# A change to a kernel

A Trainium2 kernel in Tile. Each change is traced through the code before it is run; then its result is given, and at the end why.

## The inputs

From the reference program:

~~~python
D_MODEL = 1024
BATCH = 1
SEQ = 512
DEPTH = 1
CHUNK = 64
CONV_WIDTH = D_MODEL
CONV_K = 31
LRU_WIDTH = D_MODEL
LRU_HEADS = 8
LRU_HEAD_DIM = LRU_WIDTH // LRU_HEADS
LRU_CONV_K = 4
LRU_C = 8.0
N_BRANCH = 2
N_EXPERTS = 32
TOP_K = 4
D_EXPERT = D_MODEL
SWIGLU_LIMIT = 7.0
SWIGLU_ALPHA = 1.702
MOE_BLOCK = 128
LN_EPS = 1e-5
DEEPNORM_ALPHA = (2.0 * DEPTH) ** 0.25
DEEPNORM_BETA = (8.0 * DEPTH) ** -0.25
IN_COLS = 2 * CONV_WIDTH + 2 * LRU_WIDTH + N_BRANCH * D_MODEL
kernel_name = 'hybrid_conv_rglru_moe_block'
_first_inputs = setup_inputs
~~~

The reference program's inputs, by name, type and shape:

~~~text
x: float32 [1, 512, 1024]
c: float32 [1, 1024]
w_ada: float32 [1, 1024, 6144]
b_ada: float32 [1, 6144]
w_in: float32 [1, 1024, 6144]
b_in: float32 [1, 6144]
w_cv_dw: float32 [1, 31, 1024]
b_cv_dw: float32 [1, 1024]
ln_cv_g: float32 [1, 1024]
ln_cv_b: float32 [1, 1024]
w_cv_out: float32 [1, 1024, 1024]
w_lru_conv: float32 [1, 4, 1024]
b_lru_conv: float32 [1, 1024]
w_lru_a: float32 [1, 8, 128, 128]
b_lru_a: float32 [1, 1024]
w_lru_x: float32 [1, 8, 128, 128]
b_lru_x: float32 [1, 1024]
lru_lambda: float32 [1, 1024]
w_lru_out: float32 [1, 1024, 1024]
w_o: float32 [1, 1024, 1024]
b_o: float32 [1, 1024]
ln1_g: float32 [1, 1024]
ln1_b: float32 [1, 1024]
w_router: float32 [1, 1024, 32]
b_router: float32 [1, 32]
w_up: float32 [1, 32, 1024, 2048]
b_up: float32 [1, 32, 2048]
w_down: float32 [1, 32, 1024, 1024]
b_down: float32 [1, 32, 1024]
ln2_g: float32 [1, 1024]
ln2_b: float32 [1, 1024]
~~~

## The kernel

This version passes the check below. Parts that the changes do not touch are left out, as marked.

~~~python
from contextlib import ExitStack
import concourse.bass as bass
import concourse.tile as tile
from concourse import mybir
from concourse._compat import with_exitstack
FT = mybir.dt.float32
FR = mybir.dt.float32r
BF = mybir.dt.bfloat16
I32 = mybir.dt.int32
U32 = mybir.dt.uint32
AF = mybir.ActivationFunctionType
OP = mybir.AluOpType
ET = mybir.EngineType
D = 1024
S = 512
P = 128
NT = S // P
KD = D // P
E = 32
TOPK = 4
CK = 31
LK = 4
EPS = 1e-5
ALPHA = 2.0 ** 0.25
UNIT = 256
NU = 39
NC40 = 40
R_RAW = 5
POOL_AT = 1536
PC = {}
# ... lines 31 to 35 left out
NPC = _n
ROWS = {"c": 0, "b_o": 1, "ln1_g": 2, "ln1_b": 3, "ln2_g": 4, "ln2_b": 5}
def bcast(ap, off, n, parts=P):
    return bass.AP(tensor=ap.tensor, offset=ap.offset + off, ap=[[0, parts], [1, n]])
@with_exitstack
def tile_hybrid_block(ctx, tc, A, out, dbg=None):
    nc = tc.nc
    V, SC, G, PE, SP = nc.vector, nc.scalar, nc.gpsimd, nc.tensor, nc.sync
    dbg = dbg or {}
    const = ctx.enter_context(tc.tile_pool(name="const", bufs=1))
    dram = ctx.enter_context(tc.tile_pool(name="dram", bufs=1, space=bass.MemoryType.DRAM))
    u2_d = dram.tile([S, D], FT, name="u2_d")
    h_d = dram.tile([S, D], FT, name="h_d")
    y_d = dram.tile([TOPK * S, D], FT, name="y_d")
    pc = const.tile([P, NPC], FT, name="pc")
    SP.dma_start(pc, A["pcols"])
    ident = const.tile([P, P], FT, name="ident")
    ones = const.tile([P, P], FT, name="ones")
    V.memset(ones, 1.0)
    jp = const.tile([P, P], I32, name="jp")
    G.iota(jp, pattern=[[1, P]], base=0, channel_multiplier=-1)
    V.tensor_scalar(ident, jp, 0.0, None, op0=OP.is_equal)
    eps = const.tile([P, 1], FT, name="eps")
    V.memset(eps, EPS)
    mod = const.tile([P, 48], FT, name="mod")
    def pcol(name, i, n=1):
        return pc[:, PC[name] + i:PC[name] + i + n]
    R = {}
    mixer(ctx, tc, A, const, dram, pc, pcol, ident, ones, eps, mod, u2_d, h_d, jp, R, dbg)
    experts(tc, A, const, ident, R, u2_d, y_d)
    final(tc, A, const, ident, eps, mod, h_d, y_d, out)
def mixer(ctx, tc, A, const, dram, pc, pcol, ident, ones, eps, mod, u2_d, h_d, jp, R, dbg):
    nc = tc.nc
    V, SC, G, PE, SP = nc.vector, nc.scalar, nc.gpsimd, nc.tensor, nc.sync
    st = ExitStack()
    main = st.enter_context(tc.tile_pool(name="main", bufs=1))
    mmp = st.enter_context(tc.tile_pool(name="mmp", bufs=5, space=bass.MemoryType.PSUM))
    trp = st.enter_context(tc.tile_pool(name="trp", bufs=2, space=bass.MemoryType.PSUM))
    cst = ExitStack()
    cvp = cst.enter_context(tc.tile_pool(name="cvp", bufs=1))
    def h8(name, dt=FT):
        return main.tile([P, 2048], dt, name=name, tag="h8", bufs=10)
    def t2(name, dt=FT):
        tag, n = {"pr": ("pr", 2), "sg": ("sg", 3), "gb": ("sg", 3), "m": ("sg", 3), "yh": ("yo", 3), "yo": ("yo", 3),
                  "gx": ("yo", 3)}.get(name, ("t2", 2))
        return cvp.tile([P, 512], dt, name=name, tag=tag, bufs=n)
    def cvslot(name):
        return cvp.tile([P, CK - 1 + S], FT, name=name, tag="cv", bufs=10)
    def psum():
        return mmp.tile([P, 512], FT, name="mm")
    late = iter([("ada", i) for i in range(8, 24)])
    def lates(n):
        return [x for _, x in zip(range(n), late)]
# ... lines 89 to 104 left out
    lwh = main.tile([P, 2048], FR, name="lwh", tag="lw", bufs=2)
    lwl = main.tile([P, 2048], FR, name="lwl", tag="lw", bufs=2)
    loaded = [0]
    def load_to(n):
        while loaded[0] < min(n, len(seq)):
            kind, i = seq[loaded[0]]
            t = main.tile([P, 2048], FT, name="raw", tag="raw", bufs=3)
            d = t if kind != "ada" else t.rearrange("p (a k) -> p a k", a=2)
            SP.dma_start(d, src[kind](i))
            raws[kind, i] = t
            loaded[0] += 1
    def split(kind, i, hi=None, lo=None):
        if (kind, i) in splits:
            return
        n = at[kind, i]
        load_to(n + 1)
        raw = raws.pop((kind, i))
        if kind == "lru":
            hi, lo = lwh, lwl
        hi = hi if hi is not None else main.tile([P, 2048], FR, name="whi", tag="whi", bufs=2)
        lo = lo if lo is not None else main.tile([P, 2048], FR, name="wlo", tag="wlo", bufs=2)
        SC.copy(hi, raw)
        c = 2048 if kind == "lo" or kind == "in" and (i < 8 or i >= 20) else POOL_AT
        V.tensor_sub(lo[:, :c], raw[:, :c], hi[:, :c])
        if c < 2048:
            G.tensor_sub(lo[:, c:], raw[:, c:], hi[:, c:])
        splits[kind, i] = (hi, lo)
        follow(n)
    def follow(n):
        load_to(n + 4)
        while n + 1 < len(seq) and seq[n + 1][0] == "ada" and seq[n + 1][1] >= 8:
            n += 1
            ada_late(seq[n][1])
            load_to(n + 4)
    def ada(i):
        n = at["ada", i]
        load_to(n + 1)
        w = raws.pop(("ada", i))
        for a in range(2):
            j = 2 * i + a
            wj = w[:, a * D:(a + 1) * D]
            V.scalar_tensor_tensor(wj, wj, 1.0, cs, op0=OP.mult, op1=OP.mult, accum_out=mod[:, j:j + 1])
        load_to(n + 4)
    def ada_late(i):
        w = raws.pop(("ada", i))
        v = w.rearrange("p (a k) -> p a k", a=2)
        G.tensor_mul(v, v, cs[:, None, :].to_broadcast([P, 2, D]))
        for a in range(2):
            wj = w[:, a * D:(a + 1) * D]
            SC.activation(wj, wj, AF.Identity, accum_out=mod[:, 2 * i + a:2 * i + a + 1])
    def mm3(ps, w, x, start, stop):
        (wh, wl), (xh, xl) = w, x
        PE.matmul(ps, wh, xh, start=start, stop=False)
        PE.matmul(ps, wh, xl, start=False, stop=False)
        PE.matmul(ps, wl, xh, start=False, stop=stop)
    def cols(kind, i, j, mv):
        hi, lo = splits[kind, i]
        hi, lo = hi.rearrange("p (k n) -> p k n", k=KD), lo.rearrange("p (k n) -> p k n", k=KD)
        ps = psum()
        c = slice(j * P, (j + 1) * P)
        for k in range(KD):
            (mh, ml) = mv[k // 4]
            mh, ml = mh.rearrange("p (k n) -> p k n", k=4), ml.rearrange("p (k n) -> p k n", k=4)
            mm3(ps, (hi[:, k, c], lo[:, k, c]), (mh[:, k % 4], ml[:, k % 4]), k == 0, k == KD - 1)
        return ps
    cs = cvp.tile([P, D], FT, name="cs")
# ... lines 171 to 178 left out
    def norm_stats(x, name):
        bn = const.tile([P, 2, 6], FT, name="bn" + name)
        for a in range(2):
            V.bn_stats(bn[:, a, :], x[:, a * 512:(a + 1) * 512])
        mv = const.tile([P, 4], FT, name="mv" + name)
        V.bn_aggr(mv[:, 0:2], bn.rearrange("p a b -> p (a b)"))
        SC.activation(mv[:, 2:3], mv[:, 1:2], AF.Sqrt, bias=eps)
        V.reciprocal(mv[:, 2:3], mv[:, 2:3])
        V.scalar_tensor_tensor(mv[:, 3:4], mv[:, 0:1], -1.0, mv[:, 2:3], op0=OP.mult, op1=OP.mult)
        return mv[:, 2:3], mv[:, 3:4]
    for T in range(NT):
        x = xs[T // 2][:, (T % 2) * D:(T % 2 + 1) * D]
        r, nb = norm_stats(x, f"x{T}")
        SC.activation(x, x, AF.Identity, bias=nb, scale=r)
    uT = [(h8(f"uh{i}", FR), h8(f"ul{i}", FR)) for i in range(2)]
    def uturn(k):
        V.tensor_add(mod[:, k:k + 1], mod[:, k:k + 1], pcol("b_ada", k))
        V.tensor_scalar(mod[:, 8 + k:9 + k], mod[:, 8 + k:9 + k], pcol("b_ada", 8 + k), 1.0, op0=OP.add, op1=OP.add)
        pt = trp.tile([P, 512], FT, name="tr")
        for T in range(NT):
            PE.transpose(pt[:, T * P:(T + 1) * P], xs[T // 2][:, (T % 2) * D + k * P:(T % 2) * D + (k + 1) * P], ident)
        u = t2("u")
        SC.activation(u, pt, AF.Identity, bias=mod[:, k:k + 1], scale=mod[:, 8 + k:9 + k])
        c = slice((k % 4) * 512, (k % 4 + 1) * 512)
        V.tensor_copy(uT[k // 4][0][:, c], u)
# ... lines 204 to 213 left out
    s8 = const.tile([P, 8], FT, name="s8")
    softplus_neg8(nc, const, s8, pcol("lam", 0, 8))
    ns8 = const.tile([P, 8], FT, name="ns8")
# ... lines 217 to 219 left out
    def ahead(kind, i):
        split(kind, i)
        if (kind, i) in nxt and nxt[kind, i][0] not in ("o",):
            split(*nxt[kind, i])
    qd, qp = [], []
    def run(q, n):
        while n and q:
            f = next(q[0], None)
            if f is None:
                q.pop(0)
                continue
            f()
            n -= 1
    yl = {}
    lrug = {}
    def lru_in(g, q=()):
        yb = h8(f"yb{g}")
        for c in (2 * g, 2 * g + 1):
            run(q, 4)
            ahead("in", 8 + c)
            for j in range(2):
# ... lines 241 to 246 left out
                SC.activation(y, zp[:, LK - 1:LK - 1 + S], AF.Identity, bias=pcol("b_lc", t),
                              scale=pcol("w_lc", t * LK + LK - 1))
                for k in range(LK - 1):
                    V.scalar_tensor_tensor(y, zp[:, k:k + S], pcol("w_lc", t * LK + k), y, op0=OP.mult, op1=OP.add)
        lrug[g] = [yb]
    def lru_gate(g, q=()):
        lg = h8(f"lg{g}")
        for c in (2 * g, 2 * g + 1):
            run(q, 4)
            ahead("in", 12 + c)
            for j in range(2):
                t = 2 * c + j
                ps = cols("in", 12 + c, j, uT)
                SC.activation(lg[:, (t % 4) * 512:(t % 4 + 1) * 512], ps, AF.Identity, bias=pcol("b_in", 24 + t))
        lrug[g].append(lg)
# ... lines 262 to 279 left out
    def lru_act(g):
        yb, lg, ga, a = lrug[g]
        for i in range(4):
            t, c = 4 * g + i, slice(i * 512, (i + 1) * 512)
            SC.activation(a[:, c], ga[:, c], AF.Exp, scale=s8[:, t:t + 1])
        for i in range(4):
            t, c = 4 * g + i, slice(i * 512, (i + 1) * 512)
            SC.activation(ga[:, c], ga[:, c], AF.Tanh, scale=ns8[:, t:t + 1])
            q = t2("a2")
            SC.activation(q, a[:, c], AF.Square)
# ... lines 290 to 295 left out
        def head(i):
            t, c = 4 * g + i, slice(i * 512, (i + 1) * 512)
            V.tensor_mul(yb[:, c], yb[:, c], ga[:, c])
            V.tensor_tensor_scan(ga[:, c], a[:, c], yb[:, c], 0.0, op0=OP.mult, op1=OP.add)
            if "lru" in dbg:
                SP.dma_start(dbg["lru"][t * P:(t + 1) * P, :], ga[:, c])
            V.tensor_mul(lg[:, c], ga[:, c], lg[:, c])
        def cut(i):
            if i == 0:
                yl[g] = (h8(f"ylh{g}", FR), h8(f"yll{g}", FR))
            c = slice(i * 512, (i + 1) * 512)
            SC.copy(yl[g][0][:, c], lg[:, c])
            V.tensor_sub(yl[g][1][:, c], lg[:, c], yl[g][0][:, c])
# ... lines 309 to 314 left out
    def conv_ops_dve(t):
        def first():
            acc[t] = cvslot(f"acc{t}")
            SC.activation(acc[t][:, :S], ya[t][:, CK - 1:], AF.Identity, bias=pcol("b_dw", t),
                          scale=pcol("w_dw", t * CK + CK - 1))
        yield first
        for k in range(CK - 1):
            yield lambda k=k: V.scalar_tensor_tensor(acc[t][:, :S], ya[t][:, k:k + S], pcol("w_dw", t * CK + k),
                                                     acc[t][:, :S], op0=OP.mult, op1=OP.add)
    def conv_ops_pool(t):
        def first():
            acc[t] = cvslot(f"acc{t}")
            SC.activation(acc[t][:, :S], ya[t][:, CK - 1:], AF.Identity, bias=pcol("b_dw", t),
                          scale=pcol("w_dw", t * CK + CK - 1))
        yield first
        def tap(k):
            pr = t2("pr")
            SC.activation(pr, ya[t][:, k:k + S], AF.Copy, scale=pcol("w_dw", t * CK + k))
            G.tensor_add(acc[t][:, :S], acc[t][:, :S], pr)
        for k in range(CK - 1):
            yield lambda k=k: tap(k)
    sg = {}
    def cv_gate(c):
        ahead("in", 4 + c)
        for j in range(2):
            ps = cols("in", 4 + c, j, uT)
            sg[2 * c + j] = t2("sg")
            SC.activation(sg[2 * c + j], ps, AF.Sigmoid, bias=pcol("b_in", 8 + 2 * c + j))
    def cv_val(c):
        ahead("in", c)
        for j in range(2):
            t = 2 * c + j
            ps = cols("in", c, j, uT)
            ya[t] = cvslot(f"ya{t}")
            V.memset(ya[t][:, :CK - 1], 0.0)
            V.scalar_tensor_tensor(ya[t][:, CK - 1:], ps, pcol("b_in", t), sg[t], op0=OP.add, op1=OP.mult)
            if t in dve_t:
                qd.append(conv_ops_dve(t))
            else:
                qp.append(conv_ops_pool(t))
# ... lines 355 to 372 left out
    def merge_a(c):
        ahead("in", 16 + c)
        for j in range(2):
            t = 2 * c + j
            if t % 4 == 0:
                gam[t // 4] = h8(f"ga_{t // 4}")
            ps = cols("in", 16 + c, j, uT)
            SC.activation(gam[t // 4][:, (t % 4) * 512:(t % 4 + 1) * 512], ps, AF.Sigmoid, bias=pcol("b_in", 32 + t))
# ... lines 381 to 417 left out
        PE.matmul(ps, ones, sq, start=t == 0, stop=t == 7)
    rs = t2("rs")
    SC.activation(rs, ps, AF.Sqrt, bias=eps, scale=1.0 / D)
    V.reciprocal(rs, rs)
    merge_a(3)
    cvx = [(h8(f"cvh{i}", FR), h8(f"cvl{i}", FR)) for i in range(2)]
    for t in range(8):
        V.tensor_mul(acc[t][:, :S], acc[t][:, :S], rs)
        SC.activation(acc[t][:, :S], acc[t][:, :S], AF.Silu, bias=pcol("lncv_b", t), scale=pcol("lncv_g", t))
        c = slice((t % 4) * 512, (t % 4 + 1) * 512)
        SC.copy(cvx[t // 4][0][:, c], acc[t][:, :S])
# ... lines 429 to 458 left out
    hp = hst.enter_context(tc.tile_pool(name="hp", bufs=1))
    R.update(router(tc, A, const, hp, ident, jp, dbg))
    rA, rB = h8("rA"), h8("rB")
    rC = main.tile([P, 2048], FT, name="rC", tag="raw", bufs=3)
    g1, gb, l1g, l1b = rA[:, :D], rA[:, D:], rB[:, :D], rB[:, D:]
    sc2, sh2 = rC[:, :D], rC[:, D:]
    def row_of(dst, j0):
        for a in range(2):
            pt = trp.tile([P, 512], FT, name="tr")
            for j in range(4):
                PE.transpose(pt[:, j * P:(j + 1) * P], mod[:, j0 + 4 * a + j:j0 + 4 * a + j + 1].to_broadcast([P, P]),
                             ident)
            SC.copy(dst[:, a * 512:(a + 1) * 512], pt)
    SP.dma_start(l1g, bcast(A["rows"], ROWS["ln1_g"] * D, D))
# ... lines 473 to 475 left out
    for T in range(NT):
        if T % 2 == 0:
            x2 = main.tile([P, 2048], FT, name="x2", tag="lw", bufs=2)
# ... lines 479 to 485 left out
    def hproj(T):
        x = xt[T]
        SC.activation(x, x, AF.Copy, scale=ALPHA)
        G.tensor_add(x, x, gb)
        t = hp.tile([P, D], FT, name="t", tag="t", bufs=2)
# ... lines 491 to 501 left out
    def hnorm(T, t):
        V.tensor_add(t, t, xt[T])
        r, nb = norm_stats(t, f"h{T}")
        SC.activation(t, t, AF.Identity, bias=nb, scale=r)
        V.tensor_mul(t, t, l1g)
        h = hp.tile([P, D], FT, name="h", tag="h", bufs=2)
        (V if T > 1 else G).tensor_add(h, t, l1b)
        SP.dma_start(h_d[T * P:(T + 1) * P, :], h)
        if "h" in dbg:
            SP.dma_start(dbg["h"][T * P:(T + 1) * P, :], h)
        r, nb = norm_stats(h, f"u{T}")
        SC.activation(t, h, AF.Identity, bias=nb, scale=r)
        V.tensor_mul(t, t, sc2)
        (V if T > 1 else G).tensor_add(t, t, sh2)
        SP.dma_start(u2_d[T * P:(T + 1) * P, :], t)
        if "u2" in dbg:
            SP.dma_start(dbg["u2"][T * P:(T + 1) * P, :], t)
        uu = hp.tile([P, D], FT, name="uu")
        for a in range(2):
            pt = trp.tile([P, 512], FT, name="tr")
            for j in range(4):
                k = 4 * a + j
                PE.transpose(pt[:, j * P:(j + 1) * P], t[:, k * P:(k + 1) * P], ident)
            SC.copy(uu[:, a * 512:(a + 1) * 512], pt)
        ps = trp.tile([P, E], FT, name="lg", tag="lg", bufs=1)
        for k in range(KD):
            PE.matmul(ps, uu[:, k * P:(k + 1) * P], R["wr"][:, k * E:(k + 1) * E], start=k == 0, stop=k == KD - 1)
        R["topk"](T, ps)
    ts = [hproj(0)]
    for T in range(NT):
        if T + 1 < NT:
            ts.append(hproj(T + 1))
        hnorm(T, ts[T])
    R["plan"](psum, trp, R)
    hst.close()
    st.close()
def router(tc, A, keep, const, ident, jp, dbg):
    nc = tc.nc
    V, SC, G, PE, SP = nc.vector, nc.scalar, nc.gpsimd, nc.tensor, nc.sync
    R = {}
    wr = const.tile([P, KD * E], FT, name="wr")
    SP.dma_start(wr, A["w_router"].rearrange("p k e -> p (k e)"))
    br = const.tile([P, E], FT, name="br")
    SP.dma_start(br, bcast(A["b_router"], 0, E))
    ones_b = const.tile([P, P], BF, name="ones_b")
    V.memset(ones_b, 1.0)
    tri_b = const.tile([P, P], BF, name="tri_b")
    V.tensor_scalar(tri_b, jp, 0.0, None, op0=OP.is_gt)
    it = const.tile([P, UNIT], I32, name="it")
    G.iota(it, pattern=[[1, UNIT]], base=1, channel_multiplier=0)
    slot1 = keep.tile([P, UNIT], FT, name="slot1")
    V.tensor_copy(slot1, it)
    num = const.tile([P, NC40], FT, name="num")
    V.tensor_scalar(num, slot1[:, :NC40], -1.0, None, op0=OP.add)
    pi = const.tile([P, 1], I32, name="pi")
    G.iota(pi, pattern=[[1, 1]], base=0, channel_multiplier=1)
    pf = const.tile([P, 1], FT, name="pf")
    V.tensor_copy(pf, pi)
    vid = const.tile([P, 1], FT, name="vid")
    V.tensor_scalar(vid, pf, 32.0, -32.0, op0=OP.is_ge, op1=OP.mult)
    V.tensor_add(vid, vid, pf)
    tok = const.tile([P, NT], FT, name="tok")
    for T in range(NT):
        V.tensor_scalar(tok[:, T:T + 1], pf, float(P * T - TOPK * S), None, op0=OP.add)
    aux = keep.tile([P, NT, NC40, 3], FT, name="aux")
    V.tensor_scalar(aux[:, :, :, 0], tok[:, :, None].to_broadcast([P, NT, NC40]), float(TOPK * S - S), None, op0=OP.add)
    off = keep.tile([P, 2], FT, name="off")
    V.memset(off[:, 0:1], float(S))
    V.memset(off[:, 1:2], float(TOPK * S))
    kp = const.tile([P, TOPK, E], FT, name="kp")
    for k in range(TOPK):
        V.memset(kp[:, k, :], float(k))
    selA = const.tile([P, 64], FT, name="selA")
    selB = const.tile([P, 64], FT, name="selB")
    for sel, a, b, v in ((selA, 0, 64, 0), (selA, 64, 96, -64), (selA, 96, 128, -96),
                         (selB, 64, 96, -32), (selB, 96, 128, -64)):
        V.tensor_scalar(sel[a:b], jp[a:b, :64], float(v), None, op0=OP.is_equal)
    C = const.tile([P, 4 * NC40], FT, name="C")
    V.memset(C, -1.0)
    for a, b, c in ((0, 64, 0), (64, 96, 1), (64, 96, 3), (96, 128, 2), (96, 128, 3)):
        V.tensor_copy(C[a:b, c * NC40:(c + 1) * NC40], num[a:b])
    w64 = const.tile([P, 64], FT, name="w64")
    V.tensor_scalar(w64, slot1[:, :64], -1.0, 64.0, op0=OP.mult, op1=OP.add)
    X = const.tile([P, NT, P], FT, name="X")
    M = const.tile([P, NT, E], BF, name="M")
    m8 = const.tile([P, NT, 8], FT, name="m8")
    oh = const.tile([P, NT, TOPK, E], FT, name="oh")
    ow = const.tile([P, NT, TOPK, E], FT, name="ow")
    def topk(T, ps):
        lg = const.tile([P, E], FT, name=f"lg{T}")
        ix = const.tile([P, 8], FT, name=f"ix{T}")
        iu = const.tile([P, 8], U32, name=f"iu{T}")
        V.tensor_add(lg, ps, br)
        if "logits" in dbg:
            SP.dma_start(dbg["logits"][T * P:(T + 1) * P, :], lg)
        V.max(m8[:, T], lg)
        V.max_index(iu, m8[:, T], lg)
        V.tensor_copy(ix, iu)
        V.tensor_tensor(oh[:, T], num[:, None, :E].to_broadcast([P, TOPK, E]), ix[:, :TOPK, None].to_broadcast([P, TOPK, E]),
                        op=OP.is_equal)
        with nc.allow_low_precision("a sum of zeros and one 1"):
            V.reduce_sum(M[:, T, :], oh[:, T].rearrange("p k e -> p e k"), axis=mybir.AxisListType.X)
    def weights():
        w = const.tile([P, NT, TOPK], FT, name="w4")
        sm = const.tile([P, NT], FT, name="s4")
        V.tensor_sub(w, m8[:, :, :TOPK], m8[:, :, 0:1].to_broadcast([P, NT, TOPK]))
        SC.activation(w, w, AF.Exp)
        V.reduce_sum(sm, w, axis=mybir.AxisListType.X)
        V.reciprocal(sm, sm)
        V.tensor_mul(w, w, sm[:, :, None].to_broadcast([P, NT, TOPK]))
        v, x = (o.rearrange("p t k e -> p (t k) e") for o in (oh, ow))
        V.tensor_mul(x, v, w.rearrange("p t k -> p (t k)")[:, :, None].to_broadcast([P, NT * TOPK, E]))
        V.reduce_sum(X[:, :, 64:96], ow.rearrange("p t k e -> p t e k"), axis=mybir.AxisListType.X)
        for T in range(NT):
            V.tensor_mul(ow[:, T], oh[:, T], kp)
        V.reduce_sum(X[:, :, 96:128], ow.rearrange("p t k e -> p t e k"), axis=mybir.AxisListType.X)
    def plan(psum, trp, R):
        pp = psum()
        for T in range(NT):
            for U in range(T):
                PE.matmul(pp[:, T * E:(T + 1) * E], ones_b, M[:, U, :], start=U == 0, stop=False)
            PE.matmul(pp[:, T * E:(T + 1) * E], tri_b, M[:, T, :], start=T == 0, stop=True)
        pt = psum()
        for T in range(NT):
            PE.matmul(pt[:, :E], ones_b, M[:, T, :], start=T == 0, stop=T == NT - 1)
        cnt = const.tile([P, 64], FT, name="cnt")
        key = const.tile([P, 64], FT, name="key")
        V.tensor_scalar(cnt[:, :E], pt[:, :E], float(UNIT), None, op0=OP.min)
        V.tensor_scalar(cnt[:, E:], pt[:, :E], -float(UNIT), 0.0, op0=OP.add, op1=OP.max)
        V.scalar_tensor_tensor(key, cnt, 64.0, w64, op0=OP.mult, op1=OP.add)
        junk = const.tile([P, 64], FT, name="junk64")
        kc = const.tile([P, 2], FT, name="kc")
        rk = const.tile([P, 2], FT, name="rk")
        one64 = const.tile([P, 64], FT, name="one64")
        V.memset(one64, 1.0)
        for i, sel, a in ((0, selA, 0), (1, selB, 64)):
            V.scalar_tensor_tensor(junk[a:], key[a:], 1.0, sel[a:], op0=OP.mult, op1=OP.mult, accum_out=kc[a:, i:i + 1])
            V.scalar_tensor_tensor(junk[a:], key[a:], kc[a:, i:i + 1], one64[a:], op0=OP.is_gt, op1=OP.mult,
                                   accum_out=rk[a:, i:i + 1])
        P2 = const.tile([P, 4 * NC40], FT, name="P2")
        V.tensor_scalar(P2, C, rk[:, 0:1], None, op0=OP.is_equal)
        V.scalar_tensor_tensor(P2[64:], C[64:], rk[64:, 1:2], P2[64:], op0=OP.is_equal, op1=OP.add)
        pe = psum()
        PE.matmul(pe[0:1, :NC40], vid[0:64], P2[0:64, :NC40], start=True, stop=True)
        eid = keep.tile([1, NC40], I32, name="eid")
        V.tensor_copy(eid, pe[0:1, :NC40])
        nf = const.tile([1, 4], FT, name="nf")
        for i, th in enumerate((0.0, float(P), 64.0)):
            V.scalar_tensor_tensor(junk[0:1], cnt[0:1], th, one64[0:1], op0=OP.is_gt, op1=OP.mult, accum_out=nf[:, i:i + 1])
        ni = keep.tile([1, 4], I32, name="ni")
        V.tensor_copy(ni[:, 0:3], nf[:, 0:3])
        SEL = keep.tile([P, NC40], FR, name="SEL")
        V.tensor_copy(SEL[64:], P2[64:, 3 * NC40:])
        Mf = const.tile([P, NT, E], FT, name="Mf")
        qa = const.tile([P, NT, E], FT, name="qa")
        pos = const.tile([P, NT, E], FT, name="pos")
        V.tensor_copy(Mf, M)
        V.tensor_copy(pos, pp[:, :NT * E].rearrange("p (t e) -> p t e", t=NT))
        V.scalar_tensor_tensor(qa, pos, float(UNIT), Mf, op0=OP.is_lt, op1=OP.mult)
        V.tensor_sub(Mf, Mf, qa)
        V.scalar_tensor_tensor(X[:, :, 0:32], pos, 1.0, qa, op0=OP.add, op1=OP.mult)
        V.scalar_tensor_tensor(X[:, :, 32:64], pos, 1.0 - UNIT, Mf, op0=OP.add, op1=OP.mult)
        weights()
        px = trp.tile([P, 512], FT, name="tr")
        for T in range(NT):
            PE.transpose(px[:, T * P:(T + 1) * P], X[:, T, :], ident)
        XT = const.tile([P, NT * P], FT, name="XT")
        SC.copy(XT, px)
        pS = psum()
        for T in range(NT):
            PE.matmul(pS[:, T * 3 * NC40:(T + 1) * 3 * NC40], XT[:, T * P:(T + 1) * P], P2[:, :3 * NC40],
                      start=T == 0, stop=True, skip_group_check=True)
        sv = pS[:, :NT * 3 * NC40].rearrange("p (t c i) -> p t c i", t=NT, c=3)
        pos1 = keep.tile([P, NT, NC40], FT, name="pos1")
        V.tensor_copy(pos1, sv[:, :, 0, :])
        V.scalar_tensor_tensor(aux[:, :, :, 1], sv[:, :, 2, :], float(S), tok[:, :, None].to_broadcast([P, NT, NC40]),
                               op0=OP.mult, op1=OP.add)
        V.tensor_copy(aux[:, :, :, 2], sv[:, :, 1, :])
        R.update(eid=eid, ni=ni, SEL=SEL, pos1=pos1)
    R.update(wr=wr, topk=topk, plan=plan, aux=aux, off=off, slot1=slot1)
    return R
ORDER = [r for j in range(9) for r in (j, 10 + 2 * j, 11 + 2 * j)] + [9]
TAIL = len(ORDER)
ORDER = ORDER + list(range(TAIL, NU))
def experts(tc, A, const, ident, R, u2_d, y_d):
    nc = tc.nc
    V, SC, G, PE, SP = nc.vector, nc.scalar, nc.gpsimd, nc.tensor, nc.sync
    st = ExitStack()
    st.enter_context(tc.manual_schedule())
    pool = st.enter_context(tc.tile_pool(name="moe", bufs=1))
    pps = st.enter_context(tc.tile_pool(name="moep", bufs=1, space=bass.MemoryType.PSUM))
    raw = [pool.tile([P, 2048], FT, name=f"raw{i}") for i in range(R_RAW)]
    NS = 4
    wh = [pool.tile([P, 4, 512], FR, name=f"wh{i}") for i in range(NS)]
    wl = [pool.tile([P, 4, 512], FR, name=f"wl{i}") for i in range(NS)]
    xs = [pool.tile([P, KD, 320], FR, name=f"xs{i}") for i in range(3)]
    hs = [pool.tile([P, KD, 320], FR, name=f"hs{i}") for i in range(2)]
    xg = [pool.tile([P, D], FT, name=f"xg{i}") for i in range(2)]
    yt = [pool.tile([P, D], FT, name=f"yt{i}") for i in range(2)]
    gt = [pool.tile([P, NT, P], FT, name=f"gt{i}") for i in range(2)]
    sm = [pool.tile([P, 4, 256], FT, name=f"sm{i}") for i in range(2)]
    ix = [pool.tile([P, 2], I32, name=f"ix{i}") for i in range(4)]
    wc = [pool.tile([P, 1], FT, name=f"wc{i}") for i in range(4)]
    bm = pool.tile([P, 3 * D], FR, name="bm")
    mmb = [pps.tile([P, 512], FT, name=f"mmb{i}") for i in range(4)]
    trb = [pps.tile([P, 512], FT, name=f"trb{i}") for i in range(3)]
    axb = pps.tile([P, 512], FT, name="axb")
    for i, (c0, c1) in enumerate(((0, 2048), (2048, 3 * D))):
        br, bh = raw[R_RAW - 1 - i][:, :c1 - c0], (wh, wl)[i][NS - 1].rearrange("p k n -> p (k n)")[:, :c1 - c0]
        for a in (64, 96):
            SC.dma_start(br[a:a + 32], A["b_moe"][:, c0:c1])
        SC.copy(bh[96:], br[96:])
        SC.copy(bm[64:96, c0:c1], br[64:96])
        V.tensor_sub(bm[96:, c0:c1], br[96:], bh[96:])
    for i in range(2):
        G.memset(xg[i], 0.0)
    why = "counted on the chip from one-hot rows, so within the bounds"
    n0 = nc.values_load(R["ni"][0:1, 0:1], min_val=0, max_val=NU, skip_runtime_bounds_check_because=why)
    n1 = nc.values_load(R["ni"][0:1, 1:2], min_val=0, max_val=16, skip_runtime_bounds_check_because=why)
    m64 = nc.values_load(R["ni"][0:1, 2:3], min_val=0, max_val=31, skip_runtime_bounds_check_because=why)
    ids = {}
    def expert_id(i):
        if i not in ids:
            r = ORDER[i]
            ids[i] = nc.values_load(R["eid"][0:1, r:r + 1], engines=(ET.SP,), min_val=0, max_val=E - 1,
                                    skip_runtime_bounds_check_because=why)
        return ids[i]
    def group(h):
        return (h // 2, h % 2) if h < 8 else (4 + h % 2, (h - 8) // 2)
    def load(n):
        i, h = divmod(n, 12)
        if i >= NU:
            return
        g, a = group(h)
        w = A["w_up"][bass.ds(expert_id(i), 1), g, a] if g < 4 else A["w_down"][bass.ds(expert_id(i), 1), g - 4, a]
        SP.dma_start(raw[n % R_RAW], w.rearrange("o p n -> (o p) n"))
    def split(n):
        if n >= NU * 12:
            return
        r = raw[n % R_RAW]
        h, l = (w[n % NS].rearrange("p k n -> p (k n)") for w in (wh, wl))
        SC.copy(h, r)
        V.tensor_sub(l[:, :POOL_AT], r[:, :POOL_AT], h[:, :POOL_AT])
        G.tensor_sub(l[:, POOL_AT:], r[:, POOL_AT:], h[:, POOL_AT:])
    def xi(i, b):
        return 2 if b else i % 2
    def ii(i, b):
        return 2 * b + i % 2
    def mark(i, b):
        r = ORDER[i]
        V.tensor_tensor(gt[b], R["slot1"][:, None, b * P:(b + 1) * P].to_broadcast([P, NT, P]),
                        R["pos1"][:, :, r:r + 1].to_broadcast([P, NT, P]), op=OP.is_equal)
    def find(i, b):
        for T in range(NT):
            PE.matmul(axb[:, 0:3], gt[b][:, T, :], R["aux"][:, T, ORDER[i], :], start=T == 0, stop=T == NT - 1)
    def fetch(i, b):
        j = ii(i, b)
        V.tensor_add(ix[j], axb[:, 0:2], R["off"])
        V.tensor_copy(wc[j], axb[:, 2:3])
        G.indirect_dma_start(out=xg[b], out_offset=None, in_=u2_d[:, :],
                             in_offset=bass.IndirectOffsetOnAxis(ap=ix[j][:, 0:1], axis=0),
                             bounds_check=S - 1, oob_is_err=False)
    def turn(i, b, a, t):
        for k in range(4):
            PE.transpose(trb[t][:, k * P:(k + 1) * P], xg[b][:, (4 * a + k) * P:(4 * a + k + 1) * P], ident)
    def turned(i, b, a, t):
        x, c = xs[xi(i, b)], slice(4 * a, 4 * a + 4)
        v = trb[t].rearrange("p (k n) -> p k n", k=4)
        SC.copy(x[:, c, 64:192], v)
        V.tensor_sub(x[:, c, 192:320], v, x[:, c, 64:192])
        if not b:
            G.tensor_copy(x[:, c, 0:64], x[:, c, 192:256])
    def bank(B, g, b):
        return mmb[(2 * (g % 2) + b) if len(B) == 2 else g % 4]
    def products(i, B, h):
        g, half = group(h)
        n = 12 * i + h
        w1, w2 = wh[n % NS], wl[n % NS]
        for b, m in enumerate(B):
            ps = bank(B, g, b)
            x = xs[xi(i, b)] if g < 4 else hs[b]
            for k in range(4):
                kk = 4 * half + k
                first, last = half == 0 and k == 0, half == 1 and k == 3
                if last:
                    PE.matmul(ps[:m], R["SEL"][64:, ORDER[i]:ORDER[i] + 1].to_broadcast([64, m]),
                              bm[64:, g * 512:(g + 1) * 512], start=False, stop=False)
                if m == P:
                    PE.matmul(ps, x[:, kk, 64:192], w1[:, k, :], start=first, stop=False)
                    PE.matmul(ps, x[:, kk, 192:320], w1[:, k, :], start=False, stop=False)
                    PE.matmul(ps, x[:, kk, 64:192], w2[:, k, :], start=False, stop=last)
                else:
                    PE.matmul(ps, x[:, kk, 0:P], w1[:, k, :], start=first, stop=False)
                    PE.matmul(ps, x[:, kk, 0:P], w2[:, k, :], start=False, stop=last)
    def total(B, g, b):
        ps = bank(B, g, b)
        if B[b] == P:
            return ps
        f = sm[1 - b][:64].rearrange("p c n -> p (c n)")[:, (g % 2) * 512:(g % 2 + 1) * 512]
        SC.copy(f, ps[64:])
        V.tensor_add(f, ps[:64], f)
        return f
    def gate(B, g, b):
        m = B[b]
        v = total(B, g, b)
        gl, li, sg, ac = (sm[b][:m, c] for c in range(4))
        V.tensor_scalar(gl, v[:, 0:256], 7.0, None, op0=OP.min)
        SC.activation(sg, gl, AF.Sigmoid, scale=1.702)
        V.tensor_scalar(li, v[:, 256:512], -7.0, 7.0, op0=OP.max, op1=OP.min)
        V.scalar_tensor_tensor(li, li, 1.0, gl, op0=OP.add, op1=OP.mult)
        V.tensor_mul(ac, li, sg)
    def gate_turn(B, g, b):
        m = B[b]
        for k in range(2):
            PE.transpose(trb[b][:, k * P:k * P + m], sm[b][:m, 3, k * P:(k + 1) * P], ident[:m, :m])
    def gate_turned(B, g, b):
        m = B[b]
        v = trb[b][:, :2 * P].rearrange("p (k n) -> p k n", k=2)[:, :, :m]
        c = slice(2 * g, 2 * g + 2)
        lo = 0 if m < P else 192
        SC.copy(hs[b][:, c, 64:64 + m], v)
        V.tensor_sub(hs[b][:, c, lo:lo + m], v, hs[b][:, c, 64:64 + m])
    def finish(i, B, g, b):
        m, c = B[b], slice((g - 4) * 512, (g - 3) * 512)
        SC.activation(yt[b][:m, c], total(B, g, b), AF.Copy, scale=wc[ii(i, b)][:m])
        if g == 5:
            G.indirect_dma_start(out=y_d[:, :], out_offset=bass.IndirectOffsetOnAxis(ap=ix[ii(i, b)][:m, 1:2], axis=0),
                                 in_=yt[b][:m], in_offset=None, bounds_check=TOPK * S - 1, oob_is_err=False)
    def unit(i, B):
        q = i + 1
        nq = 0 if q >= NU else 2 if ORDER[q] < 16 else 1
        blocks = range(len(B))
        TURN = (4, 6, 8, 9) if B == (64,) else (3, 5, 7, 9)
        for h in range(12):
            products(i, B, h)
            if h in TURN:
                for b in blocks:
                    gate_turn(B, TURN.index(h), b)
            for b in range(nq):
                if h == 3 + b:
                    find(q, b)
                if h in (10, 11):
                    turn(q, b, h - 10, (2, 0)[b])
            split(12 * i + h + NS - 1)
            load(12 * i + h + NS - 1 + R_RAW)
            for b in blocks:
                if h in TURN:
                    gate_turned(B, TURN.index(h), b)
                if h in (2, 4, 6, 8):
                    gate(B, (h - 2) // 2, b)
                if h == 11:
                    finish(i, B, 4, b)
            for b in range(nq):
                if h == 1 + b:
                    mark(q, b)
                if h == 3 + b:
                    fetch(q, b)
                if h in (10, 11):
                    turned(q, b, h - 10, (2, 0)[b])
        for b in blocks:
            finish(i, B, 5, b)
    for n in range(R_RAW):
        load(n)
    for b in range(2):
        mark(0, b)
        find(0, b)
        fetch(0, b)
    for n in range(NS - 1):
        split(n)
        load(n + R_RAW)
    for b in range(2):
        for a in range(2):
            turn(0, b, a, a)
            turned(0, b, a, a)
    def either(i, kinds):
        reg, B = kinds[0]
        if reg is None:
            return unit(i, B)
        with tc.If(reg > ORDER[i]) as cmp:
            unit(i, B)
        with cmp.Else():
            either(i, kinds[1:])
    for i in range(NU):
        r = ORDER[i]
        expert_id(min(i + 1, NU - 1))
        kinds = [(n1, (P, P))] * (r < 16) + [(m64, (P,))] * (r < 31) + [(None, (64,))]
        if i < TAIL:
            either(i, kinds)
        else:
            with tc.If(n0 > r):
                either(i, kinds)
    st.close()
def final(tc, A, const, ident, eps, mod, h_d, y_d, out):
    nc = tc.nc
    V, SC, G, PE, SP = nc.vector, nc.scalar, nc.gpsimd, nc.tensor, nc.sync
    with tc.tile_pool(name="fin", bufs=1) as pool, tc.tile_pool(name="finp", bufs=2, space=bass.MemoryType.PSUM) as pps:
        g2 = pool.tile([P, D], FT, name="g2")
        lg = pool.tile([P, D], FT, name="lg")
        lb = pool.tile([P, D], FT, name="lb")
        SC.dma_start(lg, bcast(A["rows"], ROWS["ln2_g"] * D, D))
        SC.dma_start(lb, bcast(A["rows"], ROWS["ln2_b"] * D, D))
        for a in range(2):
            pt = pps.tile([P, 512], FT, name="tr")
            for j in range(4):
                PE.transpose(pt[:, j * P:(j + 1) * P], mod[:, 40 + 4 * a + j:41 + 4 * a + j].to_broadcast([P, P]), ident)
            SC.copy(g2[:, a * 512:(a + 1) * 512], pt)
        hs, ys = [], []
        for T in range(NT):
            h = pool.tile([P, D], FT, name=f"h{T}")
            SC.dma_start(h, h_d[T * P:(T + 1) * P, :])
            hs.append(h)
        for T in range(NT):
            y = pool.tile([P, TOPK, D], FT, name=f"y{T}")
            SP.dma_start(y, y_d.rearrange("(k t p) d -> t p k d", k=TOPK, p=P)[T])
            ys.append(y)
        for T in range(NT):
            h, y = hs[T], ys[T]
            V.tensor_add(y[:, 0, :], y[:, 0, :], y[:, 1, :])
            G.tensor_add(y[:, 2, :], y[:, 2, :], y[:, 3, :])
            V.tensor_add(y[:, 0, :], y[:, 0, :], y[:, 2, :])
            V.tensor_mul(y[:, 0, :], y[:, 0, :], g2)
            V.scalar_tensor_tensor(h, h, ALPHA, y[:, 0, :], op0=OP.mult, op1=OP.add)
            bn = pool.tile([P, 2, 6], FT, name=f"bn{T}")
            for a in range(2):
                V.bn_stats(bn[:, a, :], h[:, a * 512:(a + 1) * 512])
            mv = pool.tile([P, 4], FT, name=f"mv{T}")
            V.bn_aggr(mv[:, 0:2], bn.rearrange("p a b -> p (a b)"))
            SC.activation(mv[:, 2:3], mv[:, 1:2], AF.Sqrt, bias=eps)
            V.reciprocal(mv[:, 3:4], mv[:, 2:3])
            V.tensor_scalar(h, h, mv[:, 0:1], mv[:, 3:4], op0=OP.subtract, op1=OP.mult)
            V.tensor_mul(h, h, lg)
            V.tensor_add(h, h, lb)
            SP.dma_start(out[T * P:(T + 1) * P, :], h)
def softplus_neg8(nc, pool, out, lam):
    V, SC = nc.vector, nc.scalar
    n = out.shape[1]
    t = [pool.tile([P, n], FT, name=f"sp{i}") for i in range(6)]
    V.tensor_scalar(t[0], lam, -1.0, None, op0=OP.mult)
    V.tensor_max(t[1], t[0], lam)
    SC.activation(t[2], t[1], AF.Exp, scale=-1.0)
    V.tensor_scalar(t[3], t[2], 2.0, None, op0=OP.add)
    V.reciprocal(t[3], t[3])
    V.tensor_mul(t[3], t[3], t[2])
    V.tensor_mul(t[4], t[3], t[3])
    terms = 9
    V.memset(t[5], 1.0 / (2 * terms + 1))
    for i in range(terms - 1, -1, -1):
        V.tensor_mul(t[5], t[5], t[4])
        V.tensor_scalar(t[5], t[5], 1.0 / (2 * i + 1), None, op0=OP.add)
    V.tensor_mul(t[5], t[5], t[3])
    V.tensor_scalar(t[0], t[0], 0.0, None, op0=OP.max)
    V.scalar_tensor_tensor(out, t[5], 2.0, t[0], op0=OP.mult, op1=OP.add)
    V.tensor_scalar(out, out, -8.0, None, op0=OP.mult)
def layout(inputs):
    import numpy as np
    a = {k: np.asarray(v) for k, v in inputs.items()}
    def colmajor(v):
        return np.ascontiguousarray(v.reshape(-1, P).T)
    def pieces(w, n):
        k, m = w.shape
        return np.ascontiguousarray(w.reshape(KD, P, m // n, n).transpose(2, 1, 0, 3)).reshape(m // n, P, KD * n)
    dw = a["w_cv_dw"][0].reshape(CK, 8, P).transpose(2, 1, 0).reshape(P, 8 * CK)
    lc = a["w_lru_conv"][0].reshape(LK, 8, P).transpose(2, 1, 0).reshape(P, 8 * LK)
    pcols = np.concatenate([colmajor(a["b_ada"][0]), colmajor(a["b_in"][0]), dw, colmajor(a["b_cv_dw"][0]),
                            colmajor(a["ln_cv_g"][0]), colmajor(a["ln_cv_b"][0]), lc, colmajor(a["b_lru_conv"][0]),
                            colmajor(a["b_lru_a"][0]), colmajor(a["b_lru_x"][0]), colmajor(a["lru_lambda"][0])], axis=1)
    rows = np.stack([a["c"][0], a["b_o"][0], a["ln1_g"][0], a["ln1_b"][0], a["ln2_g"][0], a["ln2_b"][0]])
    lru = np.concatenate([a["w_lru_a"][0], a["w_lru_x"][0]], axis=2).transpose(1, 0, 2).reshape(P, 2048)
    up = a["w_up"][0].reshape(E, 2, 4, P, 4, 256, 2).transpose(0, 4, 1, 3, 2, 6, 5)
    down = a["w_down"][0].reshape(E, 2, 4, P, 2, 512).transpose(0, 4, 1, 3, 2, 5)
    bup = a["b_up"][0].reshape(E, 4, 256, 2).transpose(0, 1, 3, 2).reshape(E, 2048)
    o = a["w_o"][0].reshape(4, 2, P, D).transpose(0, 2, 1, 3)
    c = np.ascontiguousarray
    return {
        "x": c(a["x"][0]), "pcols": c(pcols), "rows": c(rows), "w_ada": c(a["w_ada"][0].T),
        "w_in": pieces(a["w_in"][0], 256), "w_lru": c(lru), "w_lru_out": pieces(a["w_lru_out"][0], 256),
        "w_cv_out": pieces(a["w_cv_out"][0], 256), "w_o": c(o).reshape(4, P, 2048),
        "w_router": c(a["w_router"][0].reshape(KD, P, E).transpose(1, 0, 2)), "b_router": c(a["b_router"]),
        "w_up": c(up).reshape(E, 4, 2, P, 2048), "w_down": c(down).reshape(E, 2, 2, P, 2048),
        "b_moe": c(np.concatenate([bup, a["b_down"][0]], axis=1)),
    }
def kernel(**inputs):
    import concourse.bacc as _bacc
    import concourse.tile as _tile
    import numpy as _np
    from concourse.bass_utils import run_bass_kernel_spmd as _run
    nc = _bacc.Bacc("TRN2", target_bir_lowering=False, num_devices=1)
    arrays = {f"in_{k}_dram": v for k, v in layout(inputs).items()}
    aps = {k[3:-5]: nc.dram_tensor(k, v.shape, mybir.dt.from_np(v.dtype), kind="ExternalInput").ap()
           for k, v in arrays.items()}
    out = nc.dram_tensor("out_0_dram", (S, D), FT, kind="ExternalOutput").ap()
    with _tile.TileContext(nc) as tc:
        tile_hybrid_block(tc, aps, out)
    r = _run(nc, [arrays], core_ids=[0])
    return r.results[0]["out_0_dram"].reshape(1, S, D)
~~~

## The check

Each version is built for the chip and then run in the instruction-level simulator with its race detector on. The run must end, and the outputs must be finite and agree with the reference within bounds. A version can fail by a data race, a semaphore race, a deadlock, NaN or inf, wrong values, a read of memory that it has not written, or a refusal by the build. The simulator fills memory that was never written with NaN and refuses most reads of bytes that still belong to an earlier tile. Tile gives a tile its slot at its first write; tiles of one tag take their slots in the order in which the code first writes them, while other ready work may be reordered; a deadlock over slots is found when the kernel is built.

## Change 1, to the kernel above

~~~diff
--- before.py
+++ after.py
@@ -804,10 +804,11 @@
     def gate(B, g, b):
         m = B[b]
         v = total(B, g, b)
-        gl, li, sg, ac = (sm[b][:m, c] for c in range(4))
-        V.tensor_scalar(gl, v[:, 0:256], 7.0, None, op0=OP.min)
+        V.tensor_scalar(sm[b][:m, 0], v[:, 0:256], 7.0, None, op0=OP.min)
+        V.tensor_scalar(sm[b][:m, 1], v[:, 256:512], -7.0, 7.0, op0=OP.max, op1=OP.min)
+    def gated(B, g, b):
+        gl, li, sg, ac = (sm[b][:B[b], c] for c in range(4))
         SC.activation(sg, gl, AF.Sigmoid, scale=1.702)
-        V.tensor_scalar(li, v[:, 256:512], -7.0, 7.0, op0=OP.max, op1=OP.min)
         V.scalar_tensor_tensor(li, li, 1.0, gl, op0=OP.add, op1=OP.mult)
         V.tensor_mul(ac, li, sg)
     def gate_turn(B, g, b):
@@ -821,9 +822,9 @@
         lo = 0 if m < P else 192
         SC.copy(hs[b][:, c, 64:64 + m], v)
         V.tensor_sub(hs[b][:, c, lo:lo + m], v, hs[b][:, c, 64:64 + m])
-    def finish(i, B, g, b):
+    def finish(i, B, g, b, v):
         m, c = B[b], slice((g - 4) * 512, (g - 3) * 512)
-        SC.activation(yt[b][:m, c], total(B, g, b), AF.Copy, scale=wc[ii(i, b)][:m])
+        SC.activation(yt[b][:m, c], v, AF.Copy, scale=wc[ii(i, b)][:m])
         if g == 5:
             G.indirect_dma_start(out=y_d[:, :], out_offset=bass.IndirectOffsetOnAxis(ap=ix[ii(i, b)][:m, 1:2], axis=0),
                                  in_=yt[b][:m], in_offset=None, bounds_check=TOPK * S - 1, oob_is_err=False)
@@ -840,26 +841,38 @@
             for b in range(nq):
                 if h == 3 + b:
                     find(q, b)
-                if h in (10, 11):
-                    turn(q, b, h - 10, (2, 0)[b])
+                if h in (9 + b, 10 + b):
+                    turn(q, b, h - 9 - b, (2, 0)[b])
+            fold = {}
+            for b in blocks:
+                if h in (2, 4, 6, 8):
+                    gate(B, (h - 2) // 2, b)
+                if h == 11:
+                    fold[b] = total(B, 4, b)
+            for b in blocks:
+                if h - 1 in TURN[:3]:
+                    gate_turned(B, TURN.index(h - 1), b)
+            for b in range(nq):
+                if h == 4 + b:
+                    fetch(q, b)
+                if h - 1 in (9 + b, 10 + b):
+                    turned(q, b, h - 10 - b, (2, 0)[b])
             split(12 * i + h + NS - 1)
             load(12 * i + h + NS - 1 + R_RAW)
             for b in blocks:
-                if h in TURN:
-                    gate_turned(B, TURN.index(h), b)
                 if h in (2, 4, 6, 8):
-                    gate(B, (h - 2) // 2, b)
+                    gated(B, (h - 2) // 2, b)
+                if h == TURN[3]:
+                    gate_turned(B, 3, b)
                 if h == 11:
-                    finish(i, B, 4, b)
+                    finish(i, B, 4, b, fold[b])
             for b in range(nq):
                 if h == 1 + b:
                     mark(q, b)
-                if h == 3 + b:
-                    fetch(q, b)
-                if h in (10, 11):
-                    turned(q, b, h - 10, (2, 0)[b])
+        if nq == 2:
+            turned(q, 1, 1, 0)
         for b in blocks:
-            finish(i, B, 5, b)
+            finish(i, B, 5, b, total(B, 5, b))
     for n in range(R_RAW):
         load(n)
     for b in range(2):
~~~

### Trace

1. Hunks, in order.
- `gate`: now only the two clamps from `v` into `sm[b]` channels 0 and 1.
- `gated` (new): sigmoid into channel 2, product into 1, `ac` into 3.
- `finish`: takes `v` as an argument in place of calling `total`.
- `turn`: moved from h 10, 11 to h `9 + b`, `10 + b`; PSUM `trb[2]` for b=0, `trb[0]` for b=1.
- New middle block: `gate`, then `fold[b]`, then `gate_turned` one step late for `TURN[:3]`, `fetch` at `4 + b`, `turned` one step late.
- After split/load: `gated`, `gate_turned` for `TURN[3]`, `finish` of g=4.
- After the loop: `turned(q, 1, 1, 0)` if nq is 2, then `finish` of g=5.

2. What fixes the meaning of the order. `tc.manual_schedule()` covers this function, and the tiles are tracked by Tile, so dependencies follow the order in which the code issues accesses. An overwrite issued ahead of a read gives that read the newer value; a semaphore cannot restore the older one. The question at each moved read is therefore which write precedes it in the text.

3. `gate`/`gated`, B=(P,P). At h=2, `gate` writes `sm[b]` channels 0 and 1, then `gated` reads them and writes 2, 1, 3. At h=3, `gate_turn` index 0 reads channel 3. At h=4, the next `gate` writes 0 and 1, and `gated` rewrites 3 after h=3's transposes. At h=8, `gate` g=3 is followed by `gate_turn` index 3 at h=9. Each channel has its writer under the same name first, so this split keeps its values.

4. `fold` for B=(64,). `total` puts g=4 in `sm[1]`, flat columns 0:512, and g=5 in 512:1024. `finish` g=4 reads `fold[0]` at h=11, before the last `total(B, 5, b)`. The halves are disjoint. With P rows, `total` just returns the bank, and `bank` gives different banks for g=4 and g=5. Nothing is lost here.

5. `fetch` against `find`: does `axb` still hold block 0's answer? Take i=0, q=1: `ORDER[1]` is 10, below 16, so nq=2.
- h=1: `mark(q,0)`; h=2: `mark(q,1)`.
- h=3: `find(q,0)` writes `axb[:, 0:3]` with `start=T == 0`.
- h=4: the upper loop has `if h == 3 + b` true for b=1, so `find(q,1)` restarts and overwrites the same `axb[:, 0:3]`. Below it, `if h == 4 + b` is true for b=0, and `fetch(q,0)` executes `V.tensor_add(ix[j], axb[:, 0:2], R["off"])`.
- h=5: `fetch(q,1)` reads the same block 1 result.

So `ix[ii(q,0)]` and `wc[ii(q,0)]` hold block 1's rows. Previously `fetch(q,0)` ended the h=3 body, ahead of `find(q,1)`. The fault holds for every q with `ORDER[q] < 16`, that is ranks 1 to 15; rank 0 is fetched in the prologue, where find and fetch alternate properly. For rank 16 and above nq is 1 and no second `find` intervenes.

6. Consequence for rank 1. Slots 1 to 128 of that unit belong to block 0, but are never used as indices. If the unit has at most 128 tokens, block 1 matches nothing: the sums are 0, `off` gives 512 and 2048, and `bounds_check=S - 1` and `TOPK*S - 1` skip every row. If it has more, block 0 repeats block 1's rows. Either way the `y_d` rows of the first 128 slots are not scattered by this unit. Each (token, choice) row belongs to one expert's slot, so no other unit writes them with its correct indices.

7. Who else writes `y_d`? The only writer printed is the scatter in `finish`; there is no memset of it. `final` loads the full tensor, `SP.dma_start(y, y_d.rearrange(...)[T])`. Rows left untouched hold the simulator's NaN fill. `V.tensor_add(y[:, 0, :], ...)`, the layer norm and `out` depend on those rows. The scatter's output operand is `y_d[:, :]`, whole, so the builder has a writer recorded; the gap arises from run-time indices.

8. `turn`/`turned`, b=0. At h=9, `turn` a=0 writes `trb[2]`. At h=10, `turn` a=1 writes `trb[2]` in the upper loop, then `turned` a=0 (h - 10 - 0) copies `trb[2]` into chunks 0 to 3. Those chunks receive the a=1 half. For b=1, h=11 repeats this in `trb[0]`: `turn` a=1, then `turned` a=0. Every unit after the first gets half its input wrong. These values are finite, since `xg` was cleared by `G.memset(xg[i], 0.0)` and then gathered.

9. `gate_turned`. For B with P rows, TURN is (3, 5, 7, 9): transposes at 3, 5, 7 are read at 4, 6, 8, and index 3 is read in its own h=9. No overlap, and `products` needs chunks 4 to 7 only from h=10. For B=(64,), TURN is (4, 6, 8, 9): index 2 is transposed at 8, but at h=9 `gate_turn` index 3 overwrites `trb[0]` before `gate_turned(B, 2, b)` reads it. Hidden chunks 4 and 5 take 6 and 7's values: a further finite error.

10. `trb[0]` and `trb[2]` between users: `gate_turned` index 3 reads `trb[0]` at h=9, while `turn` for b=1 starts at h=10. For (P,P) block 1 uses `trb[1]`. `xs[2]` is rewritten from h=11, after the last g<4 product at h=7. No extra fault.

11. Operands. `gated` reads SBUF, `gate` reads one tensor from PSUM, `fetch` stays a VectorE read of PSUM; the Trainium skill's PSUM page allows VectorE and ScalarE to read PSUM, and no GpSimd operand was moved onto it (`G.tensor_copy` reads `xs`). No new tile is created, so no space changes. Waits follow the issued order, which gives ordered but wrong reads, not an unordered pair or a cycle.

12. Weighing. Three reads were moved behind an overwrite of their buffer: `fetch(q,0)` behind `find(q,1)`, `turned` a=0 behind `turn` a=1, and `gate_turned` index 2 behind index 3 in 64-row units. The last two alone would give finite wrong values. The first leaves rows of `y_d` unwritten for ranks 1 to 15 on every schedule, and `final` reads all of `y_d`, so the expected failure is NaN arriving through `y` into `out`. A label of never-written memory describes the cause, but the run should see it as NaN.

Verdict before the run: it produces NaN or inf (chance of passing: 2 in 100).

### Result

The version produced NaN or inf.

~~~text
NonfiniteError: y_d_62 has 394240 nan elements, 75.1953125%
~~~

## Trying a fix

Step 5 explains the 394240 NaN elements: 385 rows of 1024, 75.1953125% of one 512-row load of `y_d`. Steps 8 and 9 found two more late reads. A repair must issue each buffer's delayed reader before its next PE writer; moving the writers below keeps every engine's intended order.

~~~diff
--- before.py
+++ after.py
@@ -836,12 +836,4 @@
         for h in range(12):
             products(i, B, h)
-            if h in TURN:
-                for b in blocks:
-                    gate_turn(B, TURN.index(h), b)
-            for b in range(nq):
-                if h == 3 + b:
-                    find(q, b)
-                if h in (9 + b, 10 + b):
-                    turn(q, b, h - 9 - b, (2, 0)[b])
             fold = {}
             for b in blocks:
@@ -858,4 +850,12 @@
                 if h - 1 in (9 + b, 10 + b):
                     turned(q, b, h - 10 - b, (2, 0)[b])
+            if h in TURN:
+                for b in blocks:
+                    gate_turn(B, TURN.index(h), b)
+            for b in range(nq):
+                if h == 3 + b:
+                    find(q, b)
+                if h in (9 + b, 10 + b):
+                    turn(q, b, h - 9 - b, (2, 0)[b])
             split(12 * i + h + NS - 1)
             load(12 * i + h + NS - 1 + R_RAW)
~~~

At h=4 `fetch(q, 0)` now precedes `find(q, 1)`; at h=10 and 11 `turned` a=0 precedes `turn` a=1; in 64-row units `gate_turned` index 2 precedes transpose index 3. `gate` writes only channels 0 and 1 of `sm[b]`, so the later `gate_turn` still reads the intended channel 3. No tile or instruction is added. The remaining risk is a fault the NaN stopped the run from reaching. Chance of passing: 94 in 100.

The patched version passed the check.

The run confirms that the patched version meets the reference (it was not run on a chip). It cures the fault: each delayed reader is issued before the next writer. The early evacuations stay. With one buffer per reader, `find(q, 1)` waits for `fetch(q, 0)` and `turn` a=1 for `turned` a=0 in the same trip, so those pairs cannot overlap. No run tested the three moved writers separately.

## Why change 1 failed

The deciding rule comes from the code: dependencies follow issue order, so an overwrite issued first gives the later read the newer value. Before the change each reader closed the trip in which its buffer was written: `fetch` stood under the same `h == 3 + b` as `find`, and `turned` and `gate_turned` under the `h` of their transposes. A chip would be harmed too: the unscattered rows would hold whatever memory held (not run).

The trace in hindsight. Steps 5 to 7 decided it. Step 12's forecast that NaN comes from unwritten `y_d` rows holds; the message names `y_d` itself, so the run stopped before `out`.

No run isolates the two finite faults of steps 8 and 9, but both follow from the code. The patched version has neither, because `turn` and `gate_turn` now stand below `turned` and the late `gate_turned`. No step rested on left-out lines.

To carry over. When a read of a shared buffer is moved one loop trip later, list the next writer of that buffer in that trip and check whether it is issued before the read, for each block that shares it.
